# A change to a kernel

A Trainium2 kernel in raw Bass. Each change is traced through the code before it is run; then its result is given, and at the end why.

## The inputs

From the reference program:

~~~python
D_MODEL = 1024
BATCH = 1
SEQ = 512
DEPTH = 1
CONV_DIM = 512
CONV_WIDTH = 3
N_HEADS = 16
N_KV_HEADS = 4
HEAD_DIM = 64
GROUP = N_HEADS // N_KV_HEADS
CMP_LEN = 32
CMP_STRIDE = 16
CMP_HIDDEN = 256
SEL_LEN = 64
SEL_TOP = 16
WINDOW = 512
Q_BLOCK = 64
N_NSA_BRANCHES = 3
D_FF = -(-8 * D_MODEL // (3 * 256)) * 256
EPS = 1e-6
Q_COLS = N_HEADS * HEAD_DIM
KV_COLS = N_KV_HEADS * HEAD_DIM
IN_SIZES = (CONV_DIM, CONV_DIM, CONV_DIM, Q_COLS,
            KV_COLS, KV_COLS, KV_COLS, KV_COLS, KV_COLS, KV_COLS,
            N_NSA_BRANCHES * N_HEADS, D_MODEL, D_MODEL)
IN_COLS = sum(IN_SIZES)
N_MEM = 256
MLA_HEADS = 4
QK_NOPE = 128
QK_ROPE = 64
QK_HEAD = QK_NOPE + QK_ROPE
V_HEAD = 128
Q_LORA = 384
KV_LORA = 256
ROPE_THETA = 10000.0
Q_BLOCK_2 = 128
HG_HEADS = 4
HG_DK = 128
HG_DV = 128
HG_CHUNK = 64
MEM_HEADS = 4
MEM_HEAD_DIM = 128
MLA_WIDTH = MLA_HEADS * V_HEAD
HG_KWIDTH = HG_HEADS * HG_DK
HG_WIDTH = HG_HEADS * HG_DV
MEM_WIDTH = MEM_HEADS * MEM_HEAD_DIM
def setup_inputs(seed=0):
    out = dict(first_inputs(seed))
    for name, value in second_inputs(seed + 1).items():
        if name != "x":
            out[name + "_2"] = value
    return out
def setup_inputs(seed=0):
    import zlib
    import numpy as np
    out = dict(_drawn_inputs(seed))
    spreads = {}
    factors = {'cmp_pos_k': 8.0,
     'q_a_norm_2': 2.721,
     'mla_q_norm_2': 2.776,
     'mla_k_norm_2': 2.769,
     'hg_lb_logits_2': 8.0,
     'hg_out_norm_2': 3.986,
     'mem_q_norm_2': 3.381,
     'mla_out_norm_2': 3.414,
     'mem_out_norm_2': 3.598,
     'norm_ffn_2': 4.468}
    for name, (base, spread) in spreads.items():
        noise = np.random.default_rng([zlib.crc32(name.encode()), seed]).standard_normal(out[name].shape)
        drawn = base * np.exp(spread * noise) if base else spread * noise
        out[name] = __import__('jax').numpy.asarray(drawn.astype(out[name].dtype))
    for name, factor in factors.items():
        out[name] = (out[name] * factor).astype(out[name].dtype)
    return out
~~~

## The kernel

This version passes the check below. Parts that the changes do not touch are left out, as marked.

~~~python
from contextlib import ExitStack
import numpy as np
import concourse.bass as bass
from concourse import mybir
F32 = mybir.dt.float32
F32R = mybir.dt.float32r
I32 = mybir.dt.int32
ALU = mybir.AluOpType
ACT = mybir.ActivationFunctionType
AX = mybir.AxisListType
P = 128
D = 1024
S = 512
# ... lines 14 to 27 left out
NMEM = 256
QLORA, KVLORA, ROPE, NOPE, VH = 384, 256, 64, 128, 128
QKH = NOPE + ROPE
H2 = 4
# ... lines 32 to 93 left out
        self.sem, self.n = sem, 0
# ... lines 95 to 98 left out
LOADS = {"q": 8, "kv_cmp": 1, "k": 2, "v": 2, "attn_out": 2, "up": 2, "up_2": 2, "lat_b": 3,
         "uq_nope": 4, "uq_rope": 4, "ukv_k": 4, "ukv_v": 4}
class Job:
    def __init__(self, name, blocks, panels, chunks, groups, freed_by, cols, rows=P, natural=False,
                 tokens=S, banks=None):
# ... lines 104 to 106 left out
        self.banks = banks or list(range(self.tiles))
# ... lines 108 to 112 left out
        for n, (panel, tile, _) in enumerate(groups):
            self.last_group[tile] = n + 1
            self.end_of_panel[panel] = n + 1
# ... lines 116 to 119 left out
def make_jobs():
    a, v = "act", "dve"
    return [
# ... lines 123 to 131 left out
        Job("cmp_k", 1, 2, 8, wide(8, 1, 2), [a], CMP_HID, natural=True, rows=NKV * NCMP, banks=[1]),
        Job("cmp_v", 1, 2, 8, wide(8, 1, 2), [a], CMP_HID, natural=True, rows=NKV * NCMP, banks=[2]),
# ... lines 134 to 137 left out
        Job("mem_k", 1, 2, 4, wide(4, 4, 2), [a] * 4, 512, tokens=NMEM),
# ... lines 139 to 143 left out
        Job("mq", 1, 2, 4, wide(4, 4, 2), [a] * 4, 512),
        Job("i", 1, 2, 4, wide(4, 4, 2), [a] * 4, 512, natural=True),
        Job("uq_nope", 1, 1, 3, wide(3, 4, 1), [a] * 4, 512),
        Job("uq_rope", 1, 1, 3, wide(3, 2, 1), [a] * 2, 256),
        Job("ukv_k", 1, 1, 2, wide(2, 4, 1), [a] * 4, 512),
        Job("ukv_v", 1, 1, 2, wide(2, 4, 1), [a] * 4, 512, natural=True),
        Job("g", 1, 2, 4, wide(4, 4, 2), [a] * 4, 512),
        Job("w_out", 2, 3, 4, [(p, t, [(k, 4 * first + k) for k in range(4)])
                               for p, first in enumerate((1, 2, 0)) for t in range(4)], [v] * 4, 512),
        Job("up_2", 11, 2, 4, wide(4, 4, 2), [a, a, "val", "val"], 512),
        Job("down_2", 4, 4, 11, deep(11, 2), [v] * 2, P),
    ]
def plan(jobs, signals, splits, before, split):
    ends, loads, panel, group = [], [0, 0], 0, 0
    tenant = {}
    for job in jobs:
# ... lines 160 to 164 left out
        job.panel0, job.group0, job.load0 = panel, group, list(loads)
        job.free0 = {f: job.split0 if f == "val" else signals[f].n for f in set(job.freed_by)}
        job.tenant0 = {b: tenant.get(b) for b in job.banks}
# ... lines 168 to 170 left out
        for i in range(job.blocks):
            for h in range(job.panels):
                ends.append(group + len(job.groups) * i + job.end_of_panel[h])
                loads[(panel + job.panels * i + h) % 2] += job.loads
        panel += job.blocks * job.panels
        group += job.blocks * len(job.groups)
        for t, b in enumerate(job.banks):
            tenant[b] = (job.freed_by[t], freed(job, t, job.blocks - 1))
    return ends
def freed(job, tile, block):
    f = job.freed_by[tile]
    each = job.freed_by.count(f)
    return job.free0[f] + each * block + job.freed_by[:tile].count(f) + 1
def tile_done(job, tile, block):
    return job.group0 + len(job.groups) * block + job.last_group[tile]
def build(nc, A, out):
# ... lines 187 to 246 left out
    mem_k = at("mem_k", [P, H2, NMEM], F32, AR + 76)
# ... lines 248 to 253 left out
    sg = at("sg", [P, H2, S], F32, AR + 40)
    aT = at("aT", [P, H2, S], F32, AR + 48)
    mq = at("mq", [P, H2, S], F32, AR + 56)
# ... lines 257 to 268 left out
    qn = at("qn", [P, H2, S], F32, AR + 16)
# ... lines 270 to 286 left out
    squares = [at(f"squares{n}", [P, TT, W2], F32, kb) for n, kb in enumerate((AR + 40, AR + 56, AR + 16))]
# ... lines 288 to 294 left out
    with ctx:
        ps = [ctx.enter_context(nc.psum_tensor(f"bank{n}", [P, 512], F32)) for n in range(8)]
        def sem(name):
            return ctx.enter_context(nc.semaphore(name))
        raw_loaded = [sem(f"raw_loaded{n}") for n in range(2)]
        w_hi_done, w_lo_done, gemm_done = sem("w_hi_done"), sem("w_lo_done"), sem("gemm_done")
        signals = {f: Signal(sem(f"{f}_freed")) for f in ("act", "dve")}
        signals["val"] = Signal(sem("val_ready"))
        val_ready = signals["val"].sem
        hi_ready, lo_ready = sem("hi_ready"), sem("lo_ready")
        step = Signal(sem("dve_step"))
        x_loaded, consts_loaded, gains_loaded, w2_loaded = (sem(f"{n}_loaded") for n in ("x", "consts", "gains", "w2"))
        xT_done, h_ready, gains_ready = sem("xT_done"), sem("h_ready"), sem("gains_ready")
        gainsT_done = sem("gainsT_done")
        sq_ready, sq_used, root_ready, rstd_ready = (sem(n) for n in ("sq_ready", "sq_used", "root_ready", "rstd_ready"))
# ... lines 310 to 315 stand in the diff
            sem(n) for n in ("q_staged", "scores_done", "scores_taken", "negm_ready", "exp_done"))
        pT_done, pT_act, pT_dve, pv_done, o_taken, diag_ready = (
            sem(n) for n in ("pT_done", "pT_act", "pT_dve", "pv_done", "o_taken", "diag_ready"))
        memT_done, memT_ready, mem_loaded = sem("memT_done"), sem("memT_ready"), sem("mem_loaded")
# ... lines 320 to 322 left out
        k_turned, k_rows_ready, chunk_done, state_ready, chunk_out = (
            sem(n) for n in ("k_turned", "k_rows_ready", "chunk_done", "state_ready", "chunk_out"))
        part_sq, part_used, part_root, part_ready = (sem(n) for n in ("part_sq", "part_used", "part_root", "part_ready"))
        pos_loaded, angle_ready, angle_sin, rot_done, rope_ready = (
            sem(n) for n in ("pos_loaded", "angle_ready", "angle_sin", "rot_done", "rope_ready"))
# ... lines 328 to 334 left out
        jobs = {}
# ... lines 336 to 341 left out
        PRE = {"up": [("norm_ffn", 8)], "mem_k": [("norm_mem", 8), ("norm_mix_2", 8)],
# ... lines 343 to 370 left out
        def in_load(first):
            def load(dst, i, hh):
                return [(dst, in_cols(512 * i + first, 512, hh))]
# ... lines 374 to 408 left out
        def w_out_load(dst, i, hh):
            first = 4 * (1, 2, 0)[hh]
# ... lines 411 to 413 left out
        def in2(first, n=512):
# ... lines 415 to 457 left out
        operand_ready = {
            "mem_k": split_wait(SPLIT["norm_mem"]), "f": split_wait(SPLIT["norm_mix_2"]),
            "uq_nope": split_wait(SPLIT["cq"]), "ukv_k": split_wait(SPLIT["ckv"]),
# ... lines 461 to 502 left out
        def pool_job(pool, name):
            job = jobs[name]
            def block(i):
                for hh in range(job.panels):
# ... lines 507 to 510 left out
                    if e is not None:
                        pool.wait_ge(gemm_done, e)
# ... lines 513 to 520 left out
        def pe_job(pe, name, after=None):
            job = jobs[name]
            seen = set()
            def block(i):
# ... lines 525 to 532 left out
                for panel, tile, ks in todo:
# ... lines 534 to 540 left out
                    first = tile not in started
                    if first:
                        started.add(tile)
                        if not isinstance(i, int) or i > 0:
                            pe.wait_ge(signals[job.freed_by[tile]].sem, freed(job, tile, i - 1))
# ... lines 546 to 572 left out
                    if last_k:
                        mm.then_inc(gemm_done, 1)
# ... lines 575 to 577 left out
        def act_hi(act, n, dst, src=None, slot=None):
            act.wait_ge(val_ready, n + 1)
            act.activation(dst, val[slot][:, 0:dst.shape[-1]] if src is None else src, ACT.Copy).then_inc(hi_ready, 1)
# ... lines 581 to 587 left out
        norms = {}
# ... lines 589 to 593 left out
        add_norm("ffn", h, (xn_hi, xn_lo), "g_ffn", KC, SPLIT["norm_ffn"],
                 lambda c: (signals["dve"].sem, freed(jobs["w_o"], c % 4, c // 4)))
# ... lines 596 to 599 left out
        add_norm("cq", cq, (cq_hi, cq_lo), "q_a", 3, SPLIT["cq"],
                 lambda c: (signals["act"].sem, freed(jobs["lat_a"], c, 0)))
        add_norm("ckv", ckv, (ckv_hi, ckv_lo), "kv_a", 2, SPLIT["ckv"],
                 lambda c: (signals["act"].sem, freed(jobs["lat_b"], 0, 0)))
# ... lines 604 to 606 left out
        for n in range(H2):
            k_ = mem_k[:, n, :]
            add_parts(f"mem_k{n}", [(k_, k_, gain("mem_k"), k_)], P, NMEM,
                      lambda c: (signals["act"].sem, freed(jobs["mem_k"], 3, 0)))
        for n in range(H2):
            q_ = mq[:, n, :]
            add_parts(f"mem_q{n}", [(q_, q_, gain("mem_q"), q_)], P, S,
                      lambda c: (signals["act"].sem, freed(jobs["mq"], 3, 0)))
        for n in range(2 * H2):
            j = n % H2
            r_ = slice(ROPE * (j % 2), ROPE * (j % 2) + ROPE)
            q_, qr_, k_, kr_ = qn[:, j, :], qr[r_, j // 2, :], kn[:, j, :], krh[r_, j // 2, :]
            if n < H2:
                add_parts(f"q{j}", [(q_, q_, gain("mla_q"), q_), (qr_, qr_, gain("mla_q", 1)[r_, :], qr_)], QKH, S,
                          lambda c: (signals["act"].sem, freed(jobs["uq_rope"], 1, 0)))
            else:
                add_parts(f"k{j}", [(k_, k_, gain("mla_k"), k_), (kr[0:ROPE, :], krb[r_, :], None, kr_)], QKH, S,
                          lambda c: (signals["act"].sem, freed(jobs["ukv_k"], 3, 0)))
        add_norm("ffn_2", h, (xn_hi, xn_lo), "norm_ffn", KC, SPLIT["norm_ffn_2"],
                 lambda c: (signals["dve"].sem, freed(jobs["w_out"], c % 4, c // 4)))
# ... lines 627 to 632 left out
        def act_rstd(act, sums, dst, n, width):
            act.activation(sums, sums, ACT.Ln, scale=1.0 / width, bias=const("eps")).then_inc(root_ready, 1)
            act.wait_ge(root_ready, n + 1)
            act.activation(dst, sums, ACT.Exp, scale=-0.5).then_inc(rstd_ready, 1)
        def act_norm(act, name):
            m = norms[name]
            N = m["tokens"]
            for c, (src, *_) in enumerate(parts_of(m)):
                if m["ready"](c) is not None:
                    act.wait_ge(*m["ready"](c))
                k = m["sq0"] + c
                if k >= 2:
                    act.wait_ge(sq_used, k - 1)
                rows = src.shape[0]
                act.activation(sq[k % 2][0:rows, 0:N], src, ACT.Square).then_inc(sq_ready, 1)
            act.wait_ge(sq_used, m["sq0"] + m["chunks"])
            if m["n"] >= 2:
                act.wait_ge(*norm_done([x for x in norms.values() if x["n"] == m["n"] - 2][0]))
            act_rstd(act, ps[m["bank"]][:, 0:N], rstd[m["n"] % 2][:, 0:N], m["n"], m["width"])
            if m["split0"] is not None:
                for c in range(m["chunks"]):
                    act_hi(act, m["split0"] + c, m["dst"][0][:, c, :], slot=(m["split0"] + c) % 2)
        def pe_sum(pe, name, c):
            m = norms[name]
            N = m["tokens"]
            if c == 0 and m["n"] >= 2:
                pe.wait_ge(rstd_ready, m["n"] - 1)
# ... lines 660 to 664 left out
        def pe_norm(pe, name, first=0):
            for c in range(first, norms[name]["chunks"]):
                pe_sum(pe, name, c)
        def dve_sum(dve, name, c):
            m = norms[name]
# ... lines 670 to 673 left out
            if c == 1:
                dve.tensor_tensor(acc[:], sq[0][:], sq[1][:], ALU.add).then_inc(sq_used, 2)
            else:
                dve.wait_ge(sq_used, m["sq0"] + c)
                dve.tensor_tensor(acc[:], acc[:], sq[(m["sq0"] + c) % 2][:], ALU.add).then_inc(sq_used, 1)
        def pe_norm_rest(pe, name):
            m = norms[name]
            bank = ps[m["bank"]]
            pe.wait_ge(rstd_ready, m["n"] - 1)
# ... lines 683 to 685 left out
            pe.matmul(bank[:, :], ones[:, :], sq[(m["sq0"] + KC - 1) % 2][:, :], start=False,
                      stop=True).then_inc(sq_used, 1)
        def dve_adds(dve, name, norm):
            for i in range(2):
                for t in range(4):
                    c = 4 * i + t
                    dve.wait_ge(gemm_done, tile_done(jobs[name], t, i))
                    dve.tensor_tensor(h[:, c, :], ps[t][:, :], h[:, c, :], ALU.add).then_inc(signals["dve"].sem, 1)
                    if c:
                        dve_sum(dve, norm, c - 1)
        def pe_sums(pe):
            for x, name in enumerate(("final", "mix_2")):
                bank = ps[norms[name]["bank"]]
                pe.wait_ge(pair_used, 2 * (KC - 2))
                pe.matmul(bank[:, :], ones[:, :], acc2[x][:, :], start=True, stop=False)
                pe.wait_ge(pair_sq, 2 * KC)
                pe.matmul(bank[:, :], ones[:, :], sq[x][:, :], start=False, stop=True).then_inc(pair_used, 1)
        def dve_sums(dve, c, first=False):
            for x in range(2):
                dve.wait_ge(pair_sq, 2 * c + x + 1)
                if not first:
                    dve.wait_ge(pair_used, 2 * c + x - 3)
                dve.tensor_tensor(acc2[x][:], acc2[x][:], sq[x][:], ALU.add).then_inc(pair_used, 1)
        def act_norms(act):
            job = jobs["down"]
            def squares(i):
                for t in range(2):
                    c = 2 * i + t
                    act.wait_ge(signals["dve"].sem, freed(job, t, i))
# ... lines 715 to 723 left out
            b1 = ps[norms["final"]["bank"]]
            n1, n2 = norms["final"]["n"], norms["mix_2"]["n"]
            act_rstd(act, b1[:, :], rstd[n1 % 2][:, :], n1, D)
            act.wait_ge(*norm_done(norms["mem"]))
# ... lines 728 to 730 left out
            for c in range(KC):
                act_hi(act, SPLIT["norm_mix_2"] + c, xn_hi[:, c, :], slot=(SPLIT["norm_mix_2"] + c) % 2)
                if c == 1:
                    act_take(act, "mem_k", [mem_k[:, t, :] for t in range(H2)])
                    act_take(act, "mem_v", [mem_v[:, t, :] for t in range(2)])
        def dve_norms(dve):
            n1, n2 = norms["final"]["n"], norms["mix_2"]["n"]
            r1, r2 = rstd[n1 % 2], rstd[n2 % 2]
            dve.wait_ge(pair_sq, 2 * KC + 1)
            dve.tensor_tensor(sq[0][:], r2[:], ps[norms["mix_2"]["bank"]][:, :], ALU.mult).then_inc(between_ready, 1)
# ... lines 741 to 746 left out
            dve.wait_ge(rstd_ready, n2 + 1)
# ... lines 748 to 752 left out
            for c in range(KC):
# ... lines 754 to 756 left out
                if c == 1:
                    dve.wait_ge(gemm_done, tile_done(jobs["mem_v"], 1, 0))
# ... lines 759 to 764 left out
        def norm_done(m):
            if m["split0"] is not None:
                return lo_ready, m["split0"] + m["chunks"]
            if "parts" in m:
                return part_ready, sum(len(x["parts"]) for x in norms.values() if "parts" in x and x["n"] <= m["n"])
            return h_ready, 2 * KC
        def dve_norm(dve, name):
# ... lines 772 to 774 left out
            dve.wait_ge(rstd_ready, m["n"] + 1)
# ... lines 776 to 842 left out
        def turn(pe, it, c, b):
            k = turn_index(c, b)
            if not (isinstance(it, int) and it == 0 and k < 2):
                sg, n = pT_taken(it, k - 2)
                pe.wait_ge(sg, n)
# ... lines 848 to 857 left out
        def pv(pe, a, it, c, b):
            sg, n = pT_taken(it, turn_index(c, b))
            pe.wait_ge(sg, n)
# ... lines 861 to 907 left out
        def pe_attention(pe):
            pe.wait_ge(cmp_ready, 2)
            pe.wait_ge(signals["act"].sem, freed(jobs["cmp_v"], 0, 0))
# ... lines 911 to 920 left out
        def take_pT(eng, it, c, b):
# ... lines 922 to 929 left out
            if TURN[k][2] == "act":
                eng.activation(dst, src, ACT.Copy).then_inc(pT_act, 1)
# ... lines 932 to 1040 left out
        def pool_attention(pool):
            def stage(it, half):
                rows = slice(64 * half, 64 * half + 64)
                if isinstance(it, int) and it == 0:
                    pool.wait_ge(signals["act"].sem, freed(jobs["q"], 3, 1))
# ... lines 1046 to 1066 left out
            def body(a, it):
                first = isinstance(it, int) and it == 0
# ... lines 1069 to 1126 left out
        def dve_recurrence_inputs(dve):
# ... lines 1128 to 1133 left out
            dve_step(dve, dve.tensor_tensor(total, e[:, 0:4], e[:, 4:8], ALU.add))
            dve_step(dve, dve.reciprocal(rest, total))
            dve_step(dve, dve.tensor_tensor(lb, rest, e[:, 0:4], ALU.mult))
            dve_step(dve, dve.tensor_scalar(rest, lb, -1.0, 1.0, ALU.mult, ALU.add))
            for t in range(H2):
                dve.wait_ge(signals["act"].sem, freed(jobs["f"], t, 0))
                dve_step(dve, dve.tensor_scalar(ff[:, t, :], ff[:, t, :], rest[:, t:t + 1], lb[:, t:t + 1],
                                                ALU.mult, ALU.add))
                dve_step(dve, dve.tensor_scalar(hk[:, t, :], ff[:, t, :], -1.0, 1.0, ALU.mult, ALU.add))
            dve_step(dve, dve.tensor_scalar(ff[:], ff[:], 1.0, None, ALU.min))
            dve.wait_ge(signals["act"].sem, freed(jobs["hq"], 3, 0))
# ... lines 1145 to 1152 left out
                    dve_level_blocks(dve, n + 1)
                dve_level_keep(dve, n - 1)
            decay_ = block_f[LEVELS][:, :, :].rearrange("p h c -> p (h c)")
            dve_step(dve, dve.tensor_copy(small[:, 0:16], decay_))
# ... lines 1157 to 1163 stand in the diff
                    mm = pe.transpose(ps[4 + c][:, P * j:P * j + P], hk[:, j, P * c:P * c + P], ident)
                mm.then_inc(k_turned, 1)
        def pe_chunk(pe, c):
            if c == 0:
                pe.wait_ge(signals["act"].sem, freed(jobs["i"], 3, 0))
            if c < 3:
                pe.wait_ge(k_rows_ready, 3)
                if c == 2:
                    pe.wait_ge(state_ready, 1)
# ... lines 1173 to 1176 left out
            if c:
                pe.wait_ge(state_ready, c)
# ... lines 1179 to 1187 left out
        def act_turned_keys(act):
            for c in range(3):
                act.wait_ge(k_turned, c + 1)
                act.activation(k_rows[:, c, :], ps[4 + c][:, :], ACT.Copy).then_inc(k_rows_ready, 1)
        def act_chunk(act, c):
# ... lines 1193 to 1197 left out
            act.activation(o_rows[:, c, :], src[:, :], ACT.Copy).then_inc(chunk_out, 1)
        def dve_chunk(dve, c):
            new = ps[4 + c % 2]
            dve.wait_ge(chunk_done, 2 * c + 1 if c == 0 else 2 * c + 2)
            if c == 0:
                dve.tensor_copy(state[:].rearrange("p h e -> p (h e)"), new[:, :]).then_inc(state_ready, 1)
                return
            dve.wait_ge(state_ready, c)
            for j in range(H2):
                ins = dve.scalar_tensor_tensor(state[:, j, :], state[:, j, :], decay[:, j, c:c + 1],
                                               new[:, P * j:P * j + P], ALU.mult, ALU.add)
            ins.then_inc(state_ready, 1)
# ... lines 1210 to 1227 left out
        def dve_rows(dve, n):
            f = FIN[n]
            dve.wait_ge(rows_root, 2 * n + 2)
            for i in range(TT):
                y = f["y"][:, i, :]
                if n == 0:
                    v_ = y.rearrange("p (h e) -> p h e", e=P)
                    ins = dve.tensor_tensor(v_, v_, rinv[:, 4 * i:4 * i + 4].unsqueeze(2).to_broadcast([P, H2, P]), ALU.mult)
                else:
                    ins = dve.tensor_scalar(y, y, rinv[:, i:i + 1], None, ALU.mult)
                ins.then_inc(rows_ready, 1)
        def pe_row(pe, n, j):
            f = FIN[n]
            if j == 0:
                pe.wait_ge(rows_ready, 4 * n + 4)
            else:
                pe.wait_ge(val_ready, f["split"] + j)
            for i in range(TT):
                mm = pe.transpose(ps[f["bank"]][:, P * i:P * i + P], f["y"][:, i, P * j:P * j + P], ident)
            mm.then_inc(rows_turned, 1)
        def dve_row_out(dve, n, j):
            f = FIN[n]
            k = f["split"] + j
# ... lines 1251 to 1256 stand in the diff
                ins = dve.tensor_scalar(val[k % 2][:, :], ps[f["bank"]][:, :], gain(f["gain"], j), None, ALU.mult)
            ins.then_inc(val_ready, 1)
        def dve_row_lo(dve, n, j):
            f = FIN[n]
            k = f["split"] + j
            dve_lo(dve, k, f["out"][1][:, j, :], f["out"][0][:, j, :], slot=k % 2)
        def act_row_out(act, n, j):
            f = FIN[n]
            act_hi(act, f["split"] + j, f["out"][0][:, j, :], slot=(f["split"] + j) % 2)
        MAGIC = 1.5 * 2.0 ** 23
        TURN1, TURN2, TURN3 = 6.28125, 0.0019354820251464844, -1.7484556025237907e-07
        def dve_angles(dve):
# ... lines 1269 to 1271 left out
            for dst, shift, quarter in ((sin, 0.0, 0.0), (cos, 0.25, float(np.pi / 2))):
                dve_step(dve, dve.tensor_scalar(ra[:], rb[:], float(1 / (2 * np.pi)), shift, ALU.mult, ALU.add))
                dve_step(dve, dve.tensor_scalar(ra[:], ra[:], MAGIC, None, ALU.add))
                dve_step(dve, dve.tensor_scalar(ra[:], ra[:], MAGIC, None, ALU.subtract))
                dve_step(dve, dve.scalar_tensor_tensor(dst[:], ra[:], -TURN1, rb[:], ALU.mult, ALU.add))
                dve_step(dve, dve.scalar_tensor_tensor(dst[:], ra[:], -TURN2, dst[:], ALU.mult, ALU.add))
                dve_step(dve, dve.scalar_tensor_tensor(dst[:], ra[:], -TURN3, dst[:], ALU.mult, ALU.add))
                dve_step(dve, dve.tensor_scalar(dst[:], dst[:], quarter, 3.1415925, ALU.add, ALU.min))
                dve.tensor_scalar(dst[:], dst[:], -3.1415925, None, ALU.max).then_inc(angle_ready, 1)
        def act_angles(act):
            for n, dst in enumerate((sin, cos)):
# ... lines 1283 to 1285 left out
        def pe_rope(pe, n):
            if n == 0:
                pe.wait_ge(rope_ready, 1)
            else:
                pe.wait_ge(part_ready, part_done(f"q{2 * n - 1}"))
                pe.wait_ge(rope_ready, n + 1)
            pe.matmul(ps[6][:, :], const("rot"), ROT[n], start=True, stop=True).then_inc(rot_done, 1)
        def dve_rope(dve, n):
            x = ROT[n]
            if n == 0:
                dve.wait_ge(angle_sin, 2)
                dve.tensor_scalar(krb[:], kr[:], gain("mla_k", 1), None, ALU.mult).then_inc(rope_ready, 1)
            dve.wait_ge(rot_done, n + 1)
            dve_step(dve, dve.tensor_tensor(ra[:], x, cos[:], ALU.mult))
            dve_step(dve, dve.tensor_tensor(rb[:], ps[6][:, :], sin[:], ALU.mult))
            dve.tensor_tensor(x, ra[:], rb[:], ALU.add).then_inc(rope_ready, 1)
            if n == 0:
                dve.wait_ge(rope_ready, 2)
        def part_done(name):
            return norm_done(norms[name])[1]
        CAUSAL_PACK = [[(3, 0, 512)], [(2, 0, 384), (0, 384, 128)], [(1, 0, 256)]]
        MEM_PACK = [[(3, 0, 256), (2, 256, 256)], [(1, 0, 256), (0, 256, 256)]]
        units2 = []
        n_score = n_turn = 0
        for n in range(2 * H2):
            mla, j = n >= H2, n % H2
            pack = CAUSAL_PACK if mla else MEM_PACK
            units2.append(dict(n=n, mla=mla, head=j, pack=pack, score0=n_score, turn0=n_turn,
# ... lines 1314 to 1316 left out
            n_turn += len(pack)
        def taken_of(k):
            return (pT2_act if k % 2 == 0 else pT2_dve), k // 2 + 1
        def pe_qk2(pe, w):
# ... lines 1321 to 1326 stand in the diff
                k = w["score0"] + b
                if k >= 3:
                    pe.wait_ge(taken2, k - 2)
                for i, off, width in items:
                    o = ps[k % 3][:, off:off + width]
                    ts = slice(P * i, P * i + P)
                    if w["mla"]:
                        r = slice(ROPE * (j % 2), ROPE * (j % 2) + ROPE)
                        pe.matmul(o, qn[:, j, ts], kn[:, j, 0:width], start=True, stop=False)
                        mm = pe.matmul(o, qr[r, j // 2, ts], krh[r, j // 2, 0:width], start=False, stop=True)
                    else:
                        mm = pe.matmul(o, mq[:, j, ts], mem_k[:, j, 0:width], start=True, stop=True)
# ... lines 1339 to 1341 left out
        def dve_max2(dve, w):
# ... lines 1343 to 1345 left out
            for b, items in enumerate(w["pack"]):
                k = w["score0"] + b
                dve.wait_ge(scores2, k + 1)
                for i, off, width in items:
                    a_, _ = CONST_COLS["causal"]
                    mask = mask_of(width) if w["mla"] else consts[:, a_:a_ + width]
                    ins = dve.tensor_tensor_reduce(out=item2(w, i, width), in0=ps[k % 3][:, off:off + width], in1=mask,
                                                   scale=1.0, scalar=NEG, op0=ALU.add, op1=ALU.max,
# ... lines 1354 to 1367 left out
        def pe_tpv2(pe, w):
# ... lines 1369 to 1380 left out
            def product2(b):
                pe.wait_ge(*taken_of(w["turn0"] + b))
                for i, off, width in w["pack"][b]:
                    for kt in range(width // P):
                        mm = pe.matmul(ps[6 + n % 2][:, P * i:P * i + P],
# ... lines 1386 to 1391 stand in the diff
            for b in range(1, len(w["pack"])):
                turn2(b)
                product2(b - 1)
            product2(len(w["pack"]) - 1).then_inc(pv2, 1)
        def take2(eng, which, w):
            n = w["n"]
            if n >= 2:
                eng.wait_ge(pv2, n - 1)
            elif n == 0:
                eng.wait_ge(gemm_done, tile_done(jobs["g"], 3, 0))
            for b in range(len(w["pack"])):
                k = w["turn0"] + b
                if k % 2 != (which == "dve"):
                    continue
                eng.wait_ge(turned2, k + 1)
                width = 256 if w["mla"] and b == 2 else 512
                dst, src = pT2[n % 2][b][:, 0:width], ps[4 + k % 2][:, 0:width]
                if which == "act":
                    eng.activation(dst, src, ACT.Copy).then_inc(pT2_act, 1)
                else:
                    eng.tensor_copy(dst, src).then_inc(pT2_dve, 1)
        def dve_combine2(dve, w):
            n, j = w["n"], w["head"]
            dve.wait_ge(exp2, n + 1)
            r = mstat(3, n % 4)[:, 0:TT]
            dve_step(dve, dve.reciprocal(r, mstat(2, n % 4)[:, 0:TT]))
            dve.wait_ge(pv2, n + 1)
            y = y_mla if w["mla"] else y_mem
            dve.tensor_tensor(y[:, :, P * j:P * j + P], ps[6 + n % 2][:, :].rearrange("p (i e) -> p i e", e=P),
                              r.unsqueeze(2).to_broadcast([P, TT, P]), ALU.mult).then_inc(y_ready, 1)
        def pe_attention2(pe):
            for w in units2:
                n = w["n"]
                pe_qk2(pe, w)
                if n < 2:
                    pe_row(pe, 0, n)
# ... lines 1428 to 1450 stand in the diff
                if n == 1:
                    act_row_out(act, 0, 2)
                if n == 2:
                    act_row_out(act, 0, 3)
# ... lines 1455 to 1462 stand in the diff
            for w in units2:
                n = w["n"]
                dve_max2(dve, w)
                if n < 2:
                    dve_row_out(dve, 0, n)
                if n == 2:
                    for j in (0, 1):
                        dve_row_lo(dve, 0, j)
                    for j in (2, 3):
                        dve_row_out(dve, 0, j)
# ... lines 1473 to 1492 stand in the diff
                if j:
                    dve_row_lo(dve, 2, j - 1)
            dve_row_lo(dve, 2, 3)
# ... lines 1496 to 1498 left out
        def act_hi_from(act, n, dst, src):
            act.activation(dst, src, ACT.Copy).then_inc(hi_ready, 1)
        def act_mlp(act, name, norm):
            act_norm(act, norm)
            job = jobs[name]
            def silus(i):
                for t in range(2):
                    n = job.split0 + 2 * i + t
                    act.wait_ge(val_ready, n - 1)
                    act.wait_ge(gemm_done, tile_done(job, t, i))
                    act.activation(silu[:, t, :], ps[t][:, :], ACT.Silu).then_inc(signals["act"].sem, 1)
# ... lines 1510 to 1515 left out
        def dve_mlp(dve, name, down, norm, first_block=None):
            dve_norm(dve, norm)
            job = jobs[name]
            def products(i):
                for t in range(2):
                    dve.wait_ge(signals["act"].sem, freed(job, t, i))
                    dve.wait_ge(gemm_done, tile_done(job, t + 2, i))
# ... lines 1523 to 1530 left out
            def adds(i):
                for t in range(2):
                    dve.wait_ge(gemm_done, tile_done(job, t, i))
                    dve.tensor_tensor(h[:, 2 * i + t, :], ps[t][:, :], h[:, 2 * i + t, :],
                                      ALU.add).then_inc(signals["dve"].sem, 1)
# ... lines 1536 to 1538 left out
                    elif first_block and i_is(i, 1) and t == 0:
                        dve_sums(dve, 1, first=True)
# ... lines 1541 to 1549 left out
        def act_take(act, name, dsts, func=ACT.Copy):
            job = jobs[name]
            for t, dst in enumerate(dsts):
                act.wait_ge(gemm_done, tile_done(job, t, 0))
                act.activation(dst, ps[job.banks[t]][:, 0:dst.shape[-1]], func).then_inc(signals["act"].sem, 1)
# ... lines 1555 to 1576 left out
        def _(act):
# ... lines 1578 to 1614 left out
            act_norm(act, "mix")
            job = jobs["conv_in"]
            def copies(i):
                for t in range(4):
                    act.wait_ge(gemm_done, tile_done(job, t, i))
                    act.activation(bch[:, 4 * i + t, :], ps[t][:, :], ACT.Copy).then_inc(signals["act"].sem, 1)
            over_blocks(act, job, copies)
            job = jobs["gate_attn"]
            for i in range(2):
                for t in range(4):
                    act.wait_ge(gemm_done, tile_done(job, t, i))
# ... lines 1626 to 1631 left out
            for i in range(2):
                for t in range(4):
# ... lines 1634 to 1636 left out
                    act.wait_ge(gemm_done, tile_done(job, t, i))
                    act.activation(sig[:, n % 2, :], ps[t][:, :], ACT.Sigmoid).then_inc(signals["act"].sem, 1)
            job = jobs["q"]
            for i in range(2):
                for t in range(4):
                    act.wait_ge(gemm_done, tile_done(job, t, i))
                    act.activation(q[:, 4 * i + t, :], ps[t][:, :], ACT.Copy).then_inc(signals["act"].sem, 1)
            job = jobs["k"]
            for t in range(4):
                act.wait_ge(gemm_done, tile_done(job, t, 0))
                act.activation(kT[:, t, :], ps[t][:, :], ACT.Copy).then_inc(signals["act"].sem, 1)
            act.wait_ge(signals["dve"].sem, freed(jobs["kv_cmp"], 1, 0))
            act.activation(blk_hi[0][:], blk[0][:].rearrange("p j h n -> p j (h n)"), ACT.Copy).then_inc(blk_hi_ready, 1)
            job = jobs["v"]
            for t in range(4):
                act.wait_ge(gemm_done, tile_done(job, t, 0))
                act.activation(v_rows[:, t, :], ps[t][:, :], ACT.Copy).then_inc(signals["act"].sem, 1)
            act.wait_ge(gemm_done, tile_done(jobs["gates"], 0, 0))
            act.activation(gatesT[0:3 * NH, :], ps[0][0:3 * NH, :], ACT.Sigmoid).then_inc(signals["act"].sem, 1)
            act.activation(blk_hi[1][:], blk[1][:].rearrange("p j h n -> p j (h n)"), ACT.Copy).then_inc(blk_hi_ready, 1)
            for n, name in enumerate(("cmp_k", "cmp_v")):
                rows = slice(0, NKV * NCMP)
                act.wait_ge(gemm_done, tile_done(jobs[name], 0, 0))
                act.activation(hidT_cmp[n][rows, :], ps[jobs[name].banks[0]][rows, 0:CMP_HID],
# ... lines 1661 to 1671 left out
            act.wait_ge(gemm_done, tile_done(jobs["up"], 3, 10))
            act.dma_start(mem_rows[:], A["mem_2"][0].rearrange("(t p) d -> p t d", p=P)).then_inc(mem_loaded, 16)
            act_norm(act, "mem")
            act_norms(act)
            act.wait_ge(lb_exp, 2)
            act.activation(lbv[:, 4:12], lbv[:, 4:12], ACT.Exp).then_inc(lb_exp, 1)
            act_take(act, "f", [ff[:, t, :] for t in range(H2)], ACT.Sigmoid)
# ... lines 1679 to 1698 stand in the diff
            act_take(act, "ukv_v", [v2[:, t, :] for t in range(TT)])
# ... lines 1700 to 1707 stand in the diff
                act.wait_ge(out_turned, 2 * t + 1)
                act.activation(out_rows[:, t, 0:S], ps[out_bank(t, 0)][:, :], ACT.Copy).then_inc(out_act, 1)
        @block.vector
        def _(dve):
# ... lines 1712 to 1721 left out
            for t in range(4):
                dve.wait_ge(signals["act"].sem, freed(job, t, 2))
                dve_step(dve, dve.tensor_tensor(u[:, t, 2:S + 2], bch[:, 4 + t, :], bch[:, 8 + t, :], ALU.mult))
            for t in range(4):
# ... lines 1726 to 1729 left out
                for k in (1, 2):
                    dve_step(dve, dve.scalar_tensor_tensor(z, u[:, t, k:k + S], gain("conv_w", 4 * k + t), z,
                                                           ALU.mult, ALU.add))
# ... lines 1733 to 1737 left out
            for i in range(2):
                for t in range(4):
                    dve.wait_ge(gemm_done, tile_done(job, t, i))
                    dve.tensor_copy(mixc[:, 4 * i + t, :], ps[t][:, :]).then_inc(signals["dve"].sem, 1)
            job = jobs["gate_conv"]
            for i in range(2):
                for t in range(4):
                    n = 4 * i + t
                    dve.wait_ge(signals["act"].sem, freed(job, t, i))
# ... lines 1747 to 1749 left out
            for t in range(4):
                dve.wait_ge(gemm_done, tile_done(job, t, 0))
                kv = t // 2
                pos = GAIN_ROWS["pos_v" if kv else "pos_k"]
                for half in range(2):
                    head = 2 * (t % 2) + half
                    rows = ps[t][64 * half:64 * half + 64, :].rearrange("p (n l) -> p l n", l=CMP_STRIDE)
                    for e in range(2):
                        for jj in range(2):
                            src = rows[:, e:CMP_STRIDE:2, jj:jj + NCMP]
                            dst = blk[kv][64 * e:64 * e + 64, 8 * jj:8 * jj + 8, head, :]
                            add = gains[64 * e:64 * e + 64, pos + 8 * jj:pos + 8 * jj + 8]
                            ins = dve.tensor_tensor(dst, src, add.unsqueeze(2).to_broadcast([64, 8, NCMP]), ALU.add)
# ... lines 1763 to 1787 left out
            for i in range(2):
                for t in range(4):
                    c = 4 * i + t
                    n = job.split0 + c
                    dve.wait_ge(gemm_done, tile_done(job, t, i))
                    dve.tensor_tensor(mixp[:, :], ps[t][:, :], g_attn[:, c, :], ALU.mult).then_inc(signals["dve"].sem, 1)
                    dve.wait_ge(signals["dve"].sem, freed(job, t, i))
                    val_free(dve, n)
                    dve.tensor_tensor(val[n % 2][:, :], mixp[:, :], mixc[:, c, :], ALU.add).then_inc(val_ready, 1)
# ... lines 1797 to 1805 left out
            dve_norms(dve)
            dve_recurrence_inputs(dve)
            dve_levels(dve)
            dve_norm(dve, "cq")
# ... lines 1810 to 1827 stand in the diff
            dve_adds(dve, "w_out", "ffn_2")
            dve_mlp(dve, "up_2", "down_2", "ffn_2")
            for t in range(TT):
                dve.wait_ge(out_turned, 2 * t + 2)
                dve.tensor_copy(out_rows[:, t, S:D], ps[out_bank(t, 1)][:, :]).then_inc(out_dve, 1)
        @block.tensor
        def _(pe):
# ... lines 1835 to 1844 left out
            pe_norm(pe, "mix")
            pe.wait_ge(h_ready, 8)
            for name in SET1[:-1]:
                pe_job(pe, name)
            def turn_hidden(n):
                X = NKV * NCMP
                pe.wait_ge(signals["act"].sem, freed(jobs[f"cmp_{'kv'[n]}"], 0, 0))
# ... lines 1852 to 1855 left out
            def with_cmp_v(i, panel, tile):
                if panel == 0:
                    pe.wait_ge(signals["act"].sem, freed(jobs["gates"], 0, 0))
                    pe.wait_ge(rstd_ready, 1)
# ... lines 1860 to 1865 left out
            pe_job(pe, "cmp_v", with_cmp_v)
# ... lines 1867 to 1881 left out
            pe_job(pe, "attn_out")
            pe_job(pe, "w_o")
            pe_norm_rest(pe, "ffn")
            pe_job(pe, "up")
            def with_down(i, panel, tile):
                first = i_is(i, 0)
                if first and panel == 1:
                    pe.wait_ge(mem_loaded, 16)
                    pe.wait_ge(rstd_ready, norms["ffn"]["n"] + 1)
# ... lines 1891 to 1896 left out
                if first and panel == 2:
                    pe.wait_ge(memT_ready, KC // 2)
                    pe_norm(pe, "mem")
            pe_job(pe, "down", with_down)
            pe.wait_ge(rstd_ready, norms["mem"]["n"] + 1)
            pe_sums(pe)
            pe_job(pe, "mem_k")
            pe_job(pe, "mem_v")
            pe_job(pe, "f")
            pe_job(pe, "hq")
            pe.wait_ge(rstd_ready, norms["mix_2"]["n"] + 1)
            def with_lat_a(i, panel, tile):
                if (panel, tile) == (0, 1):
                    pe.wait_ge(hq_ready, 1)
                    pe_level(pe, -1)
                if (panel, tile) == (0, 3):
                    pe_level(pe, 0)
                if (panel, tile) == (1, 1):
                    pe_level(pe, 1)
                if (panel, tile) == (1, 3):
                    pe_level(pe, 2)
            def with_lat_b(i, panel, tile):
                if tile == 1:
                    pe_level(pe, 3 + panel)
# ... lines 1921 to 1940 stand in the diff
            pe_job(pe, "i", with_i)
# ... lines 1942 to 1948 stand in the diff
            pe_attention2(pe)
            def with_w_out(i, panel, tile):
                if i == 0 and (panel, tile) == (0, 3):
                    pe_row(pe, 2, 0)
                if i == 0 and panel == 1 and tile < 3:
                    pe_row(pe, 2, tile + 1)
            pe_job(pe, "w_out", with_w_out)
            pe_norm_rest(pe, "ffn_2")
            pe_job(pe, "up_2")
            pe_job(pe, "down_2")
            pe.wait_ge(signals["dve"].sem, freed(jobs["down_2"], 1, 3))
# ... lines 1960 to 1984 left out
~~~

## The check

Each version is built for the chip and then run in the instruction-level simulator with its race detector on. The run must end, and the outputs must be finite and agree with the reference within bounds. A version can fail by a data race, a semaphore race, a deadlock, NaN or inf, wrong values, a read of memory that it has not written, or a refusal by the build. The simulator fills memory that was never written with NaN and refuses most reads of bytes that still belong to an earlier tile.

## Change 1, to the kernel above

~~~diff
--- before.py
+++ after.py
@@ -310,6 +310,7 @@
         conv_in_ready = sem("conv_in_ready")
         mixc_ready = sem("mixc_ready")
         blk_hi_ready, blk_lo_ready = sem("blk_hi_ready"), sem("blk_lo_ready")
+        sg_ready = sem("sg_ready")
         small_turned, gates_ready, hid_ready = sem("small_turned"), sem("gates_ready"), sem("hid_ready")
         cmp_done, cmp_ready = sem("cmp_done"), sem("cmp_ready")
         q_staged, scores_done, scores_taken, negm_ready, exp_done = (
@@ -1157,7 +1158,7 @@
         HEADS = [slice(P * j, P * j + P) for j in range(H2)]
         def pe_turn_keys(pe):
             pe.wait_ge(level_mul, 2 * (LEVELS + 1))
-            pe.wait_ge(rstd_ready, norms["mem_q3"]["n"] + 1)
+            pe.wait_ge(rstd_ready, norms["mem_k3"]["n"] + 1)
             pe.wait_ge(level_kept, 4 * (LEVELS + 1))
             for c in range(3):
                 for j in range(H2):
@@ -1251,6 +1252,7 @@
             dve.wait_ge(rows_turned, 4 * n + j + 1)
             val_free(dve, k)
             if n == 0:
+                dve.wait_ge(sg_ready, 1)
                 ins = dve.scalar_tensor_tensor(val[k % 2][:, :], ps[f["bank"]][:, :], gain(f["gain"], j), sg[:, j, :],
                                                ALU.mult, ALU.mult)
             else:
@@ -1321,6 +1323,8 @@
             j = w["head"]
             if w["n"] == 0:
                 pe.wait_ge(signals["act"].sem, freed(jobs["g"], 3, 0))
+                pe.wait_ge(part_ready, part_done("mem_q3"))
+            if w["n"] == H2:
                 pe.wait_ge(part_ready, part_done("k3"))
                 pe.wait_ge(rope_ready, 4)
             for b, items in enumerate(w["pack"]):
@@ -1386,6 +1390,9 @@
                                        pT2[n % 2][b][:, off + P * kt:off + P * kt + P],
                                        rows[:, kt, P * j:P * j + P], start=kt == 0, stop=kt == width // P - 1)
                 return mm
+            if n == 0:
+                pe.wait_ge(rstd_ready, norms["k3"]["n"] + 1)
+                pe.wait_ge(rope_ready, 4)
             turn2(0)
             if n >= 2:
                 pe.wait_ge(y_ready, n - 1)
@@ -1428,23 +1435,22 @@
                 if n == 2:
                     pe_row(pe, 0, 2)
                     pe_row(pe, 0, 3)
-                if n >= 6:
-                    pe_row(pe, 1, 2 * n - 12)
+                if n == 7:
+                    pe_row(pe, 1, 0)
                 if n >= 2:
                     pe_tpv2(pe, units2[n - 2])
-                if n >= 6:
-                    pe_row(pe, 1, 2 * n - 11)
+            pe_row(pe, 1, 1)
             pe_tpv2(pe, units2[6])
+            pe_row(pe, 1, 2)
             pe_tpv2(pe, units2[7])
+            pe_row(pe, 1, 3)
         def act_attention2(act):
             for w in units2:
                 n = w["n"]
-                if n >= 6:
-                    act_row_out(act, 1, 2 * n - 12)
                 if n >= 2:
                     take2(act, "act", units2[n - 2])
-                if n >= 6:
-                    act_row_out(act, 1, 2 * n - 11)
+                if n == 7:
+                    act_row_out(act, 1, 0)
                 act_exps2(act, w)
                 if n < 2:
                     act_row_out(act, 0, n)
@@ -1455,8 +1461,11 @@
                 if n == 5:
                     act_rows(act, 1)
             take2(act, "act", units2[6])
+            act_row_out(act, 1, 1)
             take2(act, "act", units2[7])
+            act_row_out(act, 1, 2)
             act_rows(act, 2)
+            act_row_out(act, 1, 3)
             for j in range(4):
                 act_row_out(act, 2, j)
         def dve_attention2(dve):
@@ -1473,20 +1482,24 @@
                 if n == 3:
                     for j in (2, 3):
                         dve_row_lo(dve, 0, j)
-                if n >= 6:
-                    dve_row_out(dve, 1, 2 * n - 12)
+                if n == 6:
+                    dve_rows(dve, 1)
+                if n == 7:
+                    dve_row_out(dve, 1, 0)
                 if n >= 2:
                     take2(dve, "dve", units2[n - 2])
                     dve_combine2(dve, units2[n - 2])
-                if n >= 6:
-                    dve_row_out(dve, 1, 2 * n - 11)
-                    dve_row_lo(dve, 1, 2 * n - 12)
-                    dve_row_lo(dve, 1, 2 * n - 11)
-                if n == 5:
-                    dve_rows(dve, 1)
-            for w in units2[6:]:
-                take2(dve, "dve", w)
-                dve_combine2(dve, w)
+            dve_row_out(dve, 1, 1)
+            dve_row_lo(dve, 1, 0)
+            take2(dve, "dve", units2[6])
+            dve_combine2(dve, units2[6])
+            dve_row_out(dve, 1, 2)
+            dve_row_lo(dve, 1, 1)
+            take2(dve, "dve", units2[7])
+            dve_combine2(dve, units2[7])
+            dve_row_out(dve, 1, 3)
+            dve_row_lo(dve, 1, 2)
+            dve_row_lo(dve, 1, 3)
             dve_rows(dve, 2)
             for j in range(4):
                 dve_row_out(dve, 2, j)
@@ -1679,20 +1692,21 @@
             act_take(act, "hq", [hq[:, t, :] for t in range(H2)], ACT.Silu)
             act_take(act, "lat_a", [cq[:, 0, :], cq[:, 1, :], cq[:, 2, :], ckv[:, 0, :]])
             act_take(act, "lat_b", [ckv[:, 1, :], kr[:, :]])
+            act_take(act, "mq", [mq[:, t, :] for t in range(H2)])
             act_norm(act, "cq")
             act_norm(act, "ckv")
-            act_take(act, "mq", [mq[:, t, :] for t in range(H2)])
             for n in range(H2):
                 act_norm(act, f"mem_k{n}")
-            for n in range(H2):
-                act_norm(act, f"mem_q{n}")
             act_take(act, "i", [hv[:, t, :] for t in range(TT)])
             act_turned_keys(act)
             for c in range(TT):
                 act_chunk(act, c)
             act_rows(act, 0)
             act.dma_start(pos_i[:], A["positions_2"][0:1, :].to_broadcast([P, S])).then_inc(pos_loaded, 16)
-            act_take(act, "uq_nope", [qn[:, t, :] for t in range(H2)])
+            for t in range(H2):
+                act.wait_ge(gemm_done, tile_done(jobs["uq_nope"], t, 0))
+                act.activation(qn[:, t, :], ps[t][:, :], ACT.Copy).then_inc(signals["act"].sem, 1)
+                act_norm(act, f"mem_q{t}")
             act_take(act, "uq_rope", [qr[:, t, :] for t in range(2)])
             act_take(act, "ukv_k", [kn[:, t, :] for t in range(H2)])
             act_angles(act)
@@ -1700,8 +1714,11 @@
             for n in range(H2):
                 act_norm(act, f"q{n}")
             for n in range(H2):
+                act.wait_ge(gemm_done, tile_done(jobs["g"], n, 0))
+                act.activation(sg[:, n, :], ps[n][:, :], ACT.Copy).then_inc(signals["act"].sem, 1)
                 act_norm(act, f"k{n}")
-            act_take(act, "g", [sg[:, t, :] for t in range(H2)], ACT.Silu)
+            act.wait_ge(signals["act"].sem, freed(jobs["g"], 3, 0))
+            act.activation(sg[:], sg[:], ACT.Silu).then_inc(sg_ready, 1)
             act_attention2(act)
             act_mlp(act, "up_2", "ffn_2")
             for t in range(TT):
@@ -1810,18 +1827,20 @@
             dve_norm(dve, "ckv")
             for n in range(H2):
                 dve_norm(dve, f"mem_k{n}")
+            for c in range(3):
+                dve_chunk(dve, c)
             for n in range(H2):
                 dve_norm(dve, f"mem_q{n}")
-            for c in range(3):
-                dve_chunk(dve, c)
             dve_angles(dve)
             dve_rope(dve, 0)
             for n in range(H2):
                 dve_norm(dve, f"q{n}")
-                if n % 2:
-                    dve_rope(dve, n // 2 + 1)
+                if n == 2:
+                    dve_rope(dve, 1)
             for n in range(H2):
                 dve_norm(dve, f"k{n}")
+                if n == 0:
+                    dve_rope(dve, 2)
             dve_rows(dve, 0)
             dve.wait_ge(rope_ready, 4)
             dve_attention2(dve)
@@ -1921,20 +1940,26 @@
             def with_mq(i, panel, tile):
                 if panel == 0 and tile % 2:
                     pe_level(pe, 5 + tile // 2)
-                if (panel, tile) == (1, 1):
+            def with_i(i, panel, tile):
+                if (panel, tile) == (0, 0):
                     pe.wait_ge(level_kept, H2 * (LEVELS + 1))
                     pe_norm(pe, "cq")
-                if (panel, tile) == (1, 3):
+                if (panel, tile) == (0, 1):
                     pe_norm(pe, "ckv")
-            def with_i(i, panel, tile):
-                pe_norm(pe, f"mem_{'kq'[panel]}{tile}")
+                if panel == 0 and tile >= 2:
+                    pe_norm(pe, f"mem_k{tile - 2}")
+                if panel == 1 and tile < 2:
+                    pe_norm(pe, f"mem_k{tile + 2}")
+            def with_uq(i, panel, tile):
+                if tile == 0:
+                    pe.wait_ge(state_ready, 3)
+                pe_norm(pe, f"mem_q{tile}")
             def with_g(i, panel, tile):
-                if panel == 0:
-                    pe_norm(pe, f"q{tile}")
-                    if tile % 2:
-                        pe_rope(pe, tile // 2 + 1)
-                else:
-                    pe_norm(pe, f"k{tile}")
+                pe_norm(pe, f"{'qk'[panel]}{tile}")
+                if (panel, tile) == (0, 2):
+                    pe_rope(pe, 1)
+                if (panel, tile) == (1, 0):
+                    pe_rope(pe, 2)
             pe_job(pe, "lat_a", with_lat_a)
             pe_job(pe, "lat_b", with_lat_b)
             pe_job(pe, "mq", with_mq)
@@ -1942,7 +1967,8 @@
             pe_turn_keys(pe)
             for c in range(TT):
                 pe_chunk(pe, c)
-            for name in ("uq_nope", "uq_rope", "ukv_k", "ukv_v"):
+            pe_job(pe, "uq_nope", with_uq)
+            for name in ("uq_rope", "ukv_k", "ukv_v"):
                 pe_job(pe, name)
             pe_rope(pe, 0)
             pe_job(pe, "g", with_g)
~~~

### Trace

1. Hunks in order.
 - `sg_ready` is a new semaphore.
 - `pe_turn_keys` waits for the rstd of `mem_k3` instead of `mem_q3` (banks 4 to 6).
 - `dve_row_out` for n=0 waits `sg_ready`.
 - `pe_qk2` at unit 0 waits only for `mem_q3`; the `k3` and `rope_ready` waits move to unit 4.
 - `pe_tpv2` at unit 0 gains waits on the rstd of `k3` and `rope_ready` 4.
 - The four `pe_row(pe, 1, j)`, their ACT and DVE partners and `dve_rows(dve, 1)` move later, past the loop except j=0.
 - ACT takes `mq` before the `cq` norm, interleaves `mem_q` norms with the `uq_nope` takes, and copies `sg` between `k` norms with one later Silu.
 - DVE runs chunks before `mem_q`, and ropes one norm later.
 - PE hooks: `cq`, `ckv`, `mem_k` in `i`; `mem_q` in `uq_nope`; ropes at (0,2) and (1,0) of `g`.

2. Does the `i` hook deadlock? The `i` groups need `mq` banks freed, and ACT now takes `mq` before `act_norm(act, "cq")`. PE then waits `level_kept`, which DVE completes in `dve_levels` before `dve_norm(dve, "cq")`. The squares of `cq` need `lat_a` and, through `sq_used`, PE sums of earlier squares. The norm order is still cq, ckv, mem_k0 to 3, so `sq0` and `rstd_ready` counts hold. Closed.

3. Banks of `pe_turn_keys`. `rstd_ready` of `mem_k3` follows the Ln that reads the sum bank, and `act_rstd` works in place there until the Exp that increments. No `mem_q` sum is issued before `with_uq`, so banks 4 to 6 have no newer norm sum. At tile 0 `pe.wait_ge(state_ready, 3)` orders the DVE chunk reads of `ps[4 + c % 2]`. The ACT chunk reads precede the `mem_q0` squares on ACT, a strict FIFO according to the Trainium skill's TensorE page, and `sq_ready` comes after them. Closed.

4. `uq_nope` hook: `mem_q0` squares follow the copy of tile 0, which needs `gemm_done` of that tile. The callback is the parameter `after`, and its call is not printed; after `mm.then_inc(gemm_done, 1)` at its group's end, the cycle is open. The same holds for `g`: ACT copies tile n at panel 1, then squares `k{n}`. `act_norm` adds nothing to `signals["act"]`, so `freed(...)` values stay the same. `dve_chunk` c needs only PE chunks, which need only `k_rows_ready`, so moving it before `mem_q` is harmless.

5. Ropes. Counts: `krb` gives 1, rope 0 gives 2, rope 1 gives 3, rope 2 gives 4. PE rope 1 waits part of `q1` and `rope_ready` 2; DVE rope 1 follows the `q2` norm, whose sum PE issues before the rope. PE rope 2 waits `q3` and 3, after the `k0` sum. Could `ps[6]` be a norm bank, now holding the `q2` sum unread? In the earlier order the `q2` and `q3` sums came after rope 1 with no wait for the DVE read of `ps[6]`, so a passing version cannot have had them there. Closed on that inference.

6. Attention start. `pe_qk2` at unit 0 reads `mq` and `mem_k`, both normalised when `part_ready` reaches `part_done("mem_q3")`; DVE performs `mem_k` first. Banks 0 to 2 are free after the `g` copies. `kn`, `krh` and `qr` are first read at unit 4, behind `k3` and `rope_ready` 4. `dve_max2` still follows all `k` norms on DVE. `sg`: four copies, a wait for `freed(jobs["g"], 3, 0)`, one Silu, `sg_ready` 1, and DVE waits for it before reading. Closed. The other tenants of AR+40 and AR+56 are not printed, so the earlier `sg` and `mq` writes cannot be judged.

7. Tail deadlock. PE: qk 7, row(1,0), tpv 5, row(1,1), tpv 6, row(1,2), tpv 7, row(1,3). DVE: max 7, out(1,0), take/combine 5, out(1,1), lo 0, take/combine 6, out(1,2), lo 1, take/combine 7, out(1,3), lo 2, lo 3. ACT: take 5, hi 0, exps 7, take 6, hi 1, take 7, hi 2, `act_rows` 2, hi 3. Row j waits `val_ready` from out j-1, always earlier on DVE. Out 2 needs slot 0: hi 0 and lo 0 come before. Out 3 needs hi 1 and lo 1, also earlier. Lo 3 needs hi 3, after `act_rows(2)`, which needs the combine of unit 7, earlier on DVE. No cycle.

8. Which bank does `FIN[1]` use? Its line is left out. While its rows are live, scores use `ps[k % 3]`, turns `ps[4 + k % 2]`, products `ps[6 + n % 2]`. Rows (1,1) and (1,2) now sit unread while tpv 6 and tpv 7 run. In the earlier order, row(1,2) was followed at once by tpv 5 with no wait for its DVE read. Only bank 3 is outside all of these, so the bank is 3 by elimination.

9. Who next writes bank 3? `pe_job(pe, "w_out", with_w_out)` directly follows. Its default banks are 0 to 3, so tile 3 of panel 0 starts a group in bank 3. Is that ordered after DVE's read in `dve_row_out(dve, 1, 3)`?
 - The recorded tenant of bank 3 in `plan` is `g`, through `signals["act"]`; that was met long before.
 - In the earlier order, out(1,3) preceded `take2` of unit 6 on DVE, and PE's product for unit 6 waits `taken_of`, so the read was ordered.
 - Now row(1,3) is PE's last act of the attention; its DVE read comes after `combine2` of unit 7. tpv 7 waits for `take2` of unit 7, which precedes that read, so it orders nothing.

10. Other candidates for the wait. Panel order `(1, 2, 0)` consumes the operand chunks 4 to 7, then 8 to 11, then 0 to 3. `FIN[2]` is turned only in hooks from (0,3) onwards, so the operand waits must be per panel. Panel 0 would naturally wait for the `FIN[0]` splits, whose low parts are finished at unit 3. A wait for `FIN[1]` would belong to panel 1, after tile 3 of panel 0. The hook at (0,3) waits `rows_ready` 12 through `pe_row(pe, 2, 0)`, but runs after that group. The operand lines are not printed, so a stronger panel 0 wait is possible though unsupported.

11. Consequence: PE may write bank 3 while DVE reads it. The Trainium skill's PSUM page says a TensorE write and a VectorE read of one bank and quadrant must be semaphore-guarded. Tiles 0 to 2 probably give DVE enough time, but time is not an order, and the race detector looks for an order.

12. Weighing: the counts, values and queue cycles close. The first fault expected is the unordered pair on bank 3: `w_out` tile 3 of panel 0 against `dve_row_out(dve, 1, 3)`. Unseen overlays of the earlier `mq` and `sg` writes would fail the same way. The forecast is a data race, with doubt left by the unprinted operand waits.

Verdict before the run: it fails with a data race (chance of passing: 35 in 100).

### Result

The version failed with a data race.

~~~text
PsumBankConflict: PSUM bank conflict (core 0): DVE READ(bank3) and the earlier PE WRITE(bank3) both use PSUM bank 3, partitions 0-31, and nothing orders them: the earlier instruction is PE instruction #5463 and engine DVE is only synchronized with PE instructions through #5451.
Prior Instruction I-9594 :  PE Matmult out=[dt.float32@bank3_set:[[512, 128], [1, 512]]] in=[dt.float32r@hgm_hi_146_set:[[2048, 128], [1, 512]], dt.float32r@w_lo1_54_set+384:[[2048, 128], [1, 128]]] start_tensor_calc=False stop_tensor_calc=False tile_size=(128, 128) tile_position=(0, 0) 
Current Instruction I-4480 : DVE TensorScalarPtr wait:S[lo_ready]>=85 out=[dt.float32@val0_61_set:[[512, 128], [1, 512]]] in=[dt.float32@bank3_set:[[512, 128], [1, 512]], dt.float32@gains_56_set+114:[[128, 128], [1, 1]]] op0=AluOpType.mult reverse0=False op1=AluOpType.bypass reverse1=False apply_transpose=False is_tensor_scalar_addr=False is_scalar_tensor_tensor=False is_tensor_tensor_scan=False negate_second_output=False  update:S[val_ready]++1
~~~

## Trying a fix

Step 9 found it. PE #5463 is the `w_out` write of bank 3, with `w_lo1` offset 384 as tile 3; the DVE read is `dve_row_out(dve, 1, 3)`. PE needs `val_ready` at `FIN[1]["split"] + 4`; after `pe_row(pe, 1, 3)`, the wait is independent of unprinted group order.

~~~diff
--- before.py
+++ after.py
@@ -1445,4 +1445,5 @@
             pe_tpv2(pe, units2[7])
             pe_row(pe, 1, 3)
+            pe.wait_ge(val_ready, FIN[1]["split"] + 4)
         def act_attention2(act):
             for w in units2:
~~~

The awaited increment is on the instruction that reads bank 3, so every `w_out` write follows it. That read needs the fourth turned row and the splits of row 1, none of which needs `w_out`, so no cycle appears. The next `val_ready` increment needs `pe_row(pe, 2, 0)`, after the wait. Earlier faults would likely have been reported first; a hidden one in the operand waits or the third set of rows remains possible. Chance of passing: 86 in 100.

The patched version passed the check.

The pass confirms the missing order: PE's `w_out` now starts only after the last bank 3 read of `FIN[1]`; the patched version was not run on a chip. The patch orders more than needed: it also holds back tiles 0 to 2 of panel 0, giving up their overlap with DVE's tail. A wait at (0, 2) in `with_w_out` may suffice, if `pe_job`, partly left out, calls the hook before tile 3 starts; no run tried it.

## Why change 1 failed

The rule is in the message and on the Trainium skill's PSUM page: a TensorE write and a VectorE read of one bank and quadrant need a semaphore between them. Before the change, `dve_row_out` for j=3 preceded `take2` of unit 6 on DVE, and PE's products waited for that. A chip would be exposed to `PSUM_COLLISION` or an overwritten row (not run).

The trace in hindsight. Step 9 decided it: right bank, tile and read, and the lost protection. Step 1 is false in one place: "`dve_rows(dve, 1)` move later, past the loop except j=0"; it moves from `n == 5` to `n == 6`, inside the loop. Its "waits only for `mem_q3`" also leaves out the wait for `freed(jobs["g"], 3, 0)`, which stays at unit 0. Step 4 is false where it says that the PE chunks "need only `k_rows_ready`": `pe_chunk` also waits for `freed(jobs["i"], 3, 0)` and, from c=1, for `state_ready`. Those come from ACT's `i` take and from earlier `dve_chunk` calls, so its conclusion stands. Step 6 says that the other tenants of AR+40 and AR+56 are not printed; one tenant of each is, since `squares` is placed at AR+40, AR+56 and AR+16. The counts in steps 5 and 10 and the queue orders in step 7 recompute correctly. Step 7's "Out 2 needs slot 0" does not fit the message if it means `val[0]`: the read for j=3 writes `val0`, so out 2 uses `val[1]`. The waits that step 7 pairs with it, hi 0 and lo 0, are still the right ones.

Step 8 found bank 3 by elimination with `FIN` left out; the message confirms it. Its "no wait for its DVE read" is too broad: the first product of tpv 5 waits for turn 11, which DVE takes after `dve_row_out(dve, 1, 2)`, so that argument does not reach the product banks. Step 10 guessed at the unprinted operand waits; the result shows none that orders this pair, and `hgm_hi` fits its account of panel 0. Step 11's timing remark was a guess, and the message goes against it: it gives the PE write as the earlier instruction. The overlay doubt in steps 6 and 12 is settled for the simulator: the patched version keeps those writes and passes. No second fault was established.

To carry over. When reads of a PSUM bank move later on one engine, check the last of them: find the wait, direct or through other engines, that puts the bank's next writer after it, since a tenant record may name only an older job.
